# A change to a kernel

A Trainium2 kernel in raw Bass. Each change is traced through the code before it is run; then its result is given, and at the end why.

## The inputs

From the reference program:

~~~python
D_MODEL = 1024
BATCH = 1
SEQ = 512
DEPTH = 2
N_EVEN = (DEPTH + 1) // 2
N_ODD = DEPTH // 2
MEM_LEN = 256
NORM_EPS = 1e-6
MLA_HEADS = 8
MLA_NOPE = 64
MLA_ROPE = 32
MLA_QK = MLA_NOPE + MLA_ROPE
MLA_V = 64
MLA_Q_RANK = 384
MLA_KV_RANK = 256
ROPE_BASE = 10000.0
Q_BLOCK = 128
RW_HEADS = 8
RW_HEAD = 64
RW_DIM = RW_HEADS * RW_HEAD
RW_DECAY_LORA = 64
RW_AAA_LORA = 64
RW_GATE_LORA = 128
RW_LN_EPS = 64e-5
MLA_IN = MLA_Q_RANK + MLA_KV_RANK + MLA_ROPE
RW_IN = 3 * RW_DIM + RW_DECAY_LORA + RW_AAA_LORA + RW_GATE_LORA
EVEN_IN = MLA_IN + RW_IN
EVEN_MIX = MLA_HEADS * MLA_V + RW_DIM
SSM_INNER = 2 * D_MODEL
SSM_HEAD = 64
SSM_HEADS = SSM_INNER // SSM_HEAD
SSM_GROUPS = 4
SSM_STATE = 128
SSM_CONV = 4
SSM_CHUNK = 256
SSM_CONV_DIM = SSM_INNER + 2 * SSM_GROUPS * SSM_STATE
ODD_IN = SSM_INNER + SSM_CONV_DIM + SSM_HEADS
X_HEADS = 4
X_HEAD = 128
X_DIM = X_HEADS * X_HEAD
FFN_HIDDEN = -((-8 * D_MODEL) // (3 * 256)) * 256
CHUNK = 64
HEAD_DIM = 64
H_SPARSE = 8
def setup_inputs(seed=0):
    out = dict(first_inputs(seed))
    for name, value in second_inputs(seed + 1).items():
        if name != "x":
            out[name + "_2"] = value
    return out
def setup_inputs(seed=0):
    import zlib
    import numpy as np
    out = dict(_drawn_inputs(seed))
    spreads = {}
    factors = {'mla_q_norm': 6.497,
     'mla_kv_norm': 4.877,
     'mla_q_hnorm': 6.539,
     'mla_k_hnorm': 7.034,
     'rw_a0': 2.773,
     'rw_ln_b': 4.328,
     'ssm_conv_b': 2.854,
     'xa_norm_x': 6.011,
     'xa_norm_mem': 4.43,
     'xa_q_hnorm': 6.008,
     'xa_k_hnorm': 6.376,
     'mod_b_2': 4.435,
     'norm1_g_2': 7.006,
     'norm2_g_2': 5.481,
     'forget_bias_2': 2.905,
     'conv_b_2': 8.0,
     'final_g_2': 2.729}
    for name, (base, spread) in spreads.items():
        noise = np.random.default_rng([zlib.crc32(name.encode()), seed]).standard_normal(out[name].shape)
        drawn = base * np.exp(spread * noise) if base else spread * noise
        out[name] = jnp.asarray(drawn.astype(out[name].dtype))
    for name, factor in factors.items():
        out[name] = (out[name] * factor).astype(out[name].dtype)
    return out
~~~

## The kernel

This version passes the check below. Parts that the changes do not touch are left out, as marked.

~~~python
from contextlib import ExitStack
import numpy as np
import concourse.bass as bass
from concourse import mybir
F32 = mybir.dt.float32
F32R = mybir.dt.float32r
I32 = mybir.dt.int32
ALU = mybir.AluOpType
ACT = mybir.ActivationFunctionType
AX = mybir.AxisListType.X
ds = bass.ds
P = 128
S = 512
ST = S // P
# ... lines 15 to 17 left out
NEG = -1e30
# ... lines 19 to 24 left out
RT = RW // P
# ... lines 26 to 28 left out
INNER, GROUPS, STATE, SSM_H, CONV = 2048, 4, 128, 32, 4
# ... lines 30 to 33 left out
HD = 64
# ... lines 35 to 52 left out
        self.parts = []
        at = col0
# ... lines 55 to 79 left out
class K:
# ... lines 81 to 90 left out
        self.PS = ctx.enter_context(nc.psum_tensor("banks", [P, 8, 512], F32))
# ... lines 92 to 100 left out
        self.at = 0
# ... lines 102 to 108 left out
    def split_view(self, off, *dims):
        n = int(np.prod(dims))
        if (off, n) not in self.aliases:
            assert off + n <= (A_WORK if off < A_WORK else A_END), (off, dims)
            self.aliases[off, n] = self.nc.alloc_sbuf_tensor_at(f"split_{off}_{n}", [P, n], F32R,
                                                                offset=self.work_base + 4 * (off - A_WORK))
        return self.shaped(self.aliases[off, n][:, 0:n], dims)
# ... lines 116 to 178 left out
    def signals(self, n):
        out, self.free = self.free[:n], self.free[n:]
        return out if n > 1 else out[0]
# ... lines 182 to 186 left out
    def signals(self, st):
        self.rounded = st.signals(1)
# ... lines 189 to 204 left out
class Stream:
# ... lines 206 to 217 left out
        first = jobs[0][0].slice0
# ... lines 219 to 331 left out
    def run(self):
        k = self.k
        with k.stage() as st:
            self.rounded, self.slice_done, self.tile_done, self.step = st.signals(4)
            parts = [*self.opening, *(finish for _job, finish, _hi, _lo in self.jobs), *self.closing]
# ... lines 337 to 364 left out
    flush, rate, after = None, 2, None
    def of(self, stream, job):
        self.stream, self.job = stream, job
    def signals(self, st):
        self.freed = st.signals(1)
# ... lines 370 to 388 left out
    def __init__(self, dst, after=None, flush=None, side=None, beside=None):
        self.dst, self.after, self.flush, self.side, self.beside = dst, after, flush, side, beside
    def signals(self, st):
        self.freed = st.signals(1)
        if self.side:
            self.side.signals(st)
# ... lines 395 to 412 left out
    def __init__(self, T, src, hi, lo, after=None):
        self.T, self.src, self.hi, self.lo, self.after = T, src, hi, lo, after
    def signals(self, st):
        self.rounded, self.halved = st.signals(2)
# ... lines 417 to 433 left out
class Rms:
# ... lines 435 to 446 left out
    def signals(self, st):
        (self.squared, self.summed, self.averaged, self.rooted, self.inverted, self.spread, self.scaled, self.rounded,
         self.halved, self.folded) = st.signals(10)
# ... lines 450 to 480 left out
        self.bank = bank
# ... lines 482 to 531 left out
    def scale(self, dve):
# ... lines 533 to 574 left out
    def signals(self, st):
        self.rms.signals(st)
# ... lines 577 to 593 left out
        self.k, self.rms, self.gate, self.after, self.flush, self.rms_later = k, rms, gate, after, flush, rms_later
        self.ahead, self.rider = ahead, rider
    def signals(self, st):
        self.added = st.signals(1)
        if self.rms:
            self.rms.signals(st)
# ... lines 600 to 663 left out
        self.k, self.out, self.bias, self.x = k, k.mod[l], k.par[:, bc:bc + 48], k.par[:, cc:cc + DT]
        self.slot, self.sum = k.view(slot_at, DT, 512), k.view(sum_at, 512)
        self.W = k.dram["mod_w_2"][l].rearrange("(t p) n -> p t n", p=P)
    def signals(self, st):
        self.first_loaded, self.second_loaded, self.first_used, self.summed, self.made, self.added = st.signals(6)
# ... lines 669 to 745 left out
        self.k, self.T, self.bias = k, T, k.bc[f"forget_bias{l}"].unsqueeze(1).to_broadcast([P, ST, 8])
# ... lines 747 to 749 left out
    def signals(self, st):
        self.step, self.ready, self.bent, self.summed, self.staged, self.turned, self.rounded, self.done = st.signals(8)
# ... lines 752 to 783 left out
        for first in (0, self.LOW):
# ... lines 785 to 803 left out
    def __init__(self, q, k, v, mask, keys, forget=None, number=0):
        self.q, self.k, self.v, self.mask, self.keys, self.forget, self.number = q, k, v, mask, keys, forget, number
class Attend:
    opens = None
    QB, KB, SB, TB, OB = 2, 3, (6, 7), (0, 1), (4, 5)
    def __init__(self, k, heads, scale, work_at, hi, lo, dk, dv, key_tiles, ready, masked=False, idle_first=0):
        self.idle_first = idle_first
        self.k, self.heads, self.scale, self.hi, self.lo, self.ready = k, heads, scale, hi, lo, ready
        self.dk, self.dv, self.key_tiles, self.masked = dk, dv, key_tiles, masked
# ... lines 813 to 820 left out
    def signals(self, st):
        (self.q_turned, self.q_ready, self.k_turned, self.k_ready, self.scored, self.peaked, self.exped, self.p_turned,
         self.p_taken, self.mixed, self.out_done, self.o_turned, self.o_rounded, self.o_ready, self.step) = st.signals(15)
        if self.opens:
            self.opens.signals(st)
# ... lines 826 to 928 left out
    def take_q(self, act, h):
# ... lines 930 to 932 left out
        act.activation(self.qT[h % 2][0:self.dk, :], self.bank(self.QB)[0:self.dk, :], ACT.Copy,
                       scale=-self.scale).then_inc(self.q_ready, 1)
# ... lines 935 to 941 left out
    def exps(self, act, u):
# ... lines 943 to 947 left out
        act.activation(self.prob[u % 2][:, 0:n], src[:, 0:n], ACT.Exp, bias=self.top[:, u % 8:u % 8 + 1],
                       scale=-1.0, accum_out=self.total[:, u % 8:u % 8 + 1]).then_inc(self.exped, 1)
# ... lines 950 to 1044 left out
        self.k, self.heads, self.scale, self.hi, self.lo, self.aside = k, heads, scale, hi, lo, aside
        self.dk = self.dv = HD
        self.key_tiles, self.masked, self.per = (lambda t: t + 1), True, 2
# ... lines 1048 to 1055 left out
    def signals(self, st):
        super().signals(st)
        self.q_rounded, self.k_rounded, self.q_staged, self.k_staged = st.signals(4)
# ... lines 1059 to 1107 left out
        bank, q = self.bank(self.SB[u % 2])[:, 0:n], slice(t * P, (t + 1) * P)
# ... lines 1109 to 1147 left out
    def __init__(self, k, hid_hi, hid_lo, sg_at, rider, rider0, after=None, flush=None):
        self.k, self.hi, self.lo, self.after, self.flush = k, hid_hi, hid_lo, after, flush
        self.sg = k.view(sg_at, 4, S)
        self.rider, self.rider0 = rider, rider0
    def signals(self, st):
        self.bent, self.gated, self.made, self.rounded, self.halved = st.signals(5)
        if self.rider0 == 0:
            self.rider.signals(st)
# ... lines 1156 to 1202 left out
class Convolved(Finish):
    def __init__(self, k, l, tile0, hid_hi, hid_lo, cv_at, sg_at, after=None, flush=None):
        self.k, self.l, self.tile0, self.hi, self.lo, self.after, self.flush = k, l, tile0, hid_hi, hid_lo, after, flush
        self.cv, self.sg = k.view(cv_at, 4, S), k.view(sg_at, 2, S)
    def signals(self, st):
        self.begun, self.tapped, self.bent, self.made, self.rounded, self.halved = st.signals(6)
# ... lines 1209 to 1216 left out
    def scalar(self, act, q, c):
        if c >= 1:
            act.wait_ge(self.halved, 2 * c)
        for j in range(4):
            self.stream.await_tile(act, q, j)
            at = self.column(c, j)
            act.activation(self.cv[:, j, :], self.stream.bank(q, j), ACT.Identity, bias=col(self.k, f"conv_b_2{self.l}", at),
                           scale=col(self.k, f"conv_w_2{self.l}2", at)).then_inc(self.begun, 1)
# ... lines 1225 to 1266 left out
class Mixed(Finish):
    def __init__(self, k, xbc, sg_at, after=None, flush=None, tile0=0, before=None):
        self.tile0, self.before = tile0, before
        self.k, self.xbc, self.sg, self.after, self.flush = k, xbc, k.view(sg_at, 4, S), after, flush
    def signals(self, st):
        self.begun, self.tapped, self.bent, self.made = st.signals(4)
# ... lines 1273 to 1279 left out
    def scalar(self, act, q, c):
        for j in range(4):
# ... lines 1282 to 1284 left out
            act.activation(self.xbc[:, at, :], self.stream.bank(q, j), ACT.Identity, bias=col(self.k, "ssm_conv_b", at),
                           scale=col(self.k, "ssm_conv_w3", at)).then_inc(self.begun, 1)
# ... lines 1287 to 1322 left out
class SiluNormed(Finish):
    SUM, SPREAD = 4, 5
    def __init__(self, k, y, sg_at, norms, after=None, flush=None):
        self.k, self.y, self.sg, self.norms, self.after, self.flush = k, y, k.view(sg_at, 4, S), norms, after, flush
    def signals(self, st):
        self.bent, self.gated, self.made = st.signals(3)
        self.norms[0].signals(st)
        for turn, norm in enumerate(self.norms):
            norm.fold_first(norm.T)
            norm.follow(self.norms[0], turn)
    def await_free(self, eng, c):
        eng.wait_ge(self.gated, 4 * c + 4)
        eng.wait_ge(self.norms[c].scaled, 4 * c + 4)
# ... lines 1336 to 1385 left out
    def __init__(self, G, after=None, flush=None):
        self.G, self.after, self.flush = G, after, flush
    def signals(self, st):
        self.gated = st.signals(1)
# ... lines 1390 to 1398 left out
class MixBranches(Finish):
    def __init__(self, G, first, hi, lo, after=None, flush=None):
        self.G, self.first, self.hi, self.lo, self.after, self.flush = G, first, hi, lo, after, flush
    def signals(self, st):
        self.gated, self.made, self.rounded, self.halved = st.signals(4)
# ... lines 1404 to 1409 left out
    def scalar(self, act, q, c):
# ... lines 1411 to 1413 left out
        for j in range(4):
            n = 4 * c + j
            act.wait_ge(self.made, n + 1)
            act.activation(self.hi(n), self.G[:, n, :], ACT.Copy).then_inc(self.rounded, 1)
            if j % 2:
                yield
    def vector(self, dve, link, q, c):
# ... lines 1421 to 1434 left out
        for j in range(4):
            n = 4 * c + j
            dve.wait_ge(self.rounded, n + 1)
            dve.tensor_tensor(self.lo(n), self.G[:, n, :], self.hi(n), ALU.subtract).then_inc(self.halved, 1)
# ... lines 1439 to 1446 left out
    ins = dve.scalar_tensor_tensor(out=r, in0=t, scalar=1.5, in1=r, op0=ALU.add, op1=ALU.mult)
# ... lines 1448 to 1453 left out
    nc, PS = k.nc, k.PS
# ... lines 1455 to 1504 left out
def setup(k):
    nc, dram, PS = k.nc, k.dram, k.PS
    k.ident, k.ones = k.const(P), k.const(P)
# ... lines 1508 to 1510 left out
    k.upper = k.const(P)
# ... lines 1512 to 1548 left out
    k.pick, k.spread = k.const(ROW), k.const(P)
    k.mu_kept, k.ka_kept = k.const(14), k.const(RT)
    picks = k.view(at_tile(50), P)
# ... lines 1552 to 1554 left out
    at = A_WORK + n_tiles * P + ST * D
# ... lines 1556 to 1560 left out
    with k.stage() as st:
# ... lines 1562 to 1574 left out
        def _(sp):
# ... lines 1576 to 1582 left out
            for dst, name in ((k.dt_bias, "ssm_dt_bias"), (k.a_neg, "ssm_a_log")):
                sp.dma_start(dst[0:SSM_H, :], dram[name][0].rearrange("(p a) -> p a", a=1)).then_inc(small_in, 16)
# ... lines 1585 to 1588 left out
        def _(act):
# ... lines 1590 to 1605 left out
            act.activation(k.a_neg[0:SSM_H, :], k.a_neg[0:SSM_H, :], ACT.Exp).then_inc(sin_ready, 1)
# ... lines 1607 to 1640 left out
        def _(pe):
# ... lines 1642 to 1653 left out
            for t in range(n_tiles):
                pe.wait_ge(taken, n - 3)
                pe.transpose(PS[:, n % 4, 0:P], staging[:, t, :], k.ident).then_inc(turned, 1)
# ... lines 1657 to 1659 left out
            pe.transpose(PS[:, n % 4, 0:P], picks, k.ident).then_inc(turned, 1)
# ... lines 1661 to 1665 left out
        def _(dve):
# ... lines 1667 to 1674 left out
            dve.tensor_copy(k.pick, picks[:, 0:ROW]).then_inc(picked, 1)
# ... lines 1676 to 1713 left out
            dve.tensor_copy(k.spread, PS[:, n % 4, 0:P]).then_inc(taken, 1)
# ... lines 1715 to 1747 left out
    def __init__(self, k, at=A_WORK):
        self.k, self.at = k, at
# ... lines 1750 to 1763 left out
        at, self.half = self.half + S // 2, None
        return self.k.view(at, a, b)
class MemHalves:
# ... lines 1767 to 1771 left out
    def signals(self, st):
        self.scaled, self.rounded, self.halved = st.signals(3)
    def more(self, block):
        pass
    def scalar(self, act, q, c):
        for _ in range(self.idle):
            yield
        for t in range(DT):
            act.wait_ge(self.scaled, t + 1)
            act.activation(self.hi(t), self.tmp[:, t % 3, :], ACT.Copy).then_inc(self.rounded, 1)
            yield
    def vector(self, dve, link, q, c):
        for _ in range(self.idle):
            yield
        for t in range(DT + 1):
            if t < DT:
                if t >= 3:
                    dve.wait_ge(self.halved, t - 2)
                dve.tensor_scalar(self.tmp[:, t % 3, :], self.k.memT[:, t, :], col(self.k, f"xa_norm_mem{self.l}", t), None,
                                  ALU.mult).then_inc(self.scaled, 1)
            if t >= 1:
                dve.wait_ge(self.rounded, t)
                dve.tensor_tensor(self.lo(t - 1), self.tmp[:, (t - 1) % 3, :], self.hi(t - 1),
                                  ALU.subtract).then_inc(self.halved, 1)
# ... lines 1796 to 1808 left out
    def signals(self, st):
        self.averaged, self.rooted, self.normed = st.signals(3)
# ... lines 1811 to 1831 left out
class QueryRoots:
# ... lines 1833 to 1839 left out
    def signals(self, st):
        self.summed, self.rooted = st.signals(2)
# ... lines 1842 to 1849 left out
    def vector(self, dve, link, c, taken):
# ... lines 1851 to 1855 left out
        dve.tensor_tensor(sum_, self.rv, self.rest.unsqueeze(2).to_broadcast(self.shape), ALU.add).then_inc(self.summed, 1)
# ... lines 1857 to 1863 left out
class CrossAttend(Attend):
# ... lines 1865 to 1869 left out
    def signals(self, st):
        super().signals(st)
        self.low = st.signals(1)
# ... lines 1873 to 1877 left out
        at = t * len(self.heads) + h
# ... lines 1879 to 1892 left out
    def take_q(self, act, h):
# ... lines 1894 to 1896 left out
        act.activation(self.qT[h % 2][0:self.dk, :], self.bank(self.QB)[0:self.dk, :], ACT.Copy).then_inc(self.q_ready, 1)
# ... lines 1898 to 1900 left out
    def exps(self, act, u):
# ... lines 1902 to 1905 left out
        act.activation(self.prob[u % 2][:, 0:n], self.bank(self.SB[u % 2])[:, 0:n], ACT.Exp, bias=self.top[:, u % 8:u % 8 + 1],
                       scale=self.root(u), accum_out=self.total[:, u % 8:u % 8 + 1]).then_inc(self.exped, 1)
# ... lines 1908 to 1919 left out
def cross_attention(k, plan, l, name, out_halves, opening, squares_at, rows_at, spare_at, halves_at, mem_at, mem_halves_at,
# ... lines 1921 to 1947 left out
    if l == 0:
# ... lines 1949 to 1952 left out
        mixed = Mixed(k, xbc, SCRATCH_AT + 7 * S, after=rms_next, flush=0)
# ... lines 1954 to 1965 left out
SCRATCH_AT = SG_AT + 4 * S
# ... lines 1967 to 2001 left out
def at_tile(n):
    return A_WORK + n * S
# ... lines 2004 to 2062 left out
class Latents(Finish):
    def __init__(self, k, c, rope, k_rope, after, q_norm, kv_norm, memory):
        self.k, self.c, self.rope, self.k_rope, self.after, self.memory = k, c, rope, k_rope, after, memory
        self.q_norm, self.kv_norm = q_norm, kv_norm
    def signals(self, st):
        self.freed, self.rope_taken, self.rope_turned, self.rope_ready = st.signals(4)
        self.q_norm.signals(st)
        self.kv_norm.signals(st)
    def await_free(self, eng, c):
        eng.wait_ge(self.freed, c + 1)
        if c == 1:
            eng.wait_ge(self.kv_norm.scaled, 2)
            eng.wait_ge(self.rope_ready, 1)
    def tensor(self, pe, c, t):
# ... lines 2077 to 2080 left out
        if c == 1 and t == 2:
            pe.wait_ge(self.memory.scaled, DT // 2)
# ... lines 2083 to 2092 left out
    def sum_kv(self, pe):
        pe.wait_ge(self.q_norm.scaled, 3)
# ... lines 2095 to 2098 left out
    def scalar(self, act, q, c):
        norm, first = (self.q_norm, 0) if c == 0 else (self.kv_norm, 3)
# ... lines 2101 to 2106 left out
        if c == 0:
            self.stream.await_tile(act, q, 3)
            act.activation(self.rope, self.stream.bank(q, 3)[0:ROPE, :], ACT.Copy).then_inc(self.rope_taken, 1)
# ... lines 2110 to 2126 left out
        self.q, self.squares, self.latents, self.after = q, squares, latents, after
    def signals(self, st):
        self.squared = st.signals(1)
# ... lines 2130 to 2145 left out
class KeysValues(Finish):
    def __init__(self, kk, v, squares, after):
        self.kk, self.squares, self.after = kk, squares, after
        self.heads = kk.rearrange("p t (h d) -> p t h d", d=QK)
        self.v = v.rearrange("p t (h d) -> p t h d", d=V_MLA)
    def signals(self, st):
        self.taken, self.squared = st.signals(2)
    def await_free(self, eng, c):
        eng.wait_ge(self.taken, 4 * c + 4)
    def scalar(self, act, q, c):
        heads = slice(4 * c, 4 * c + 4)
        for t in range(ST):
# ... lines 2158 to 2160 left out
            act.activation(self.v[:, t, heads, :], bank[:, :, NOPE:], ACT.Copy).then_inc(self.taken, 1)
# ... lines 2162 to 2171 left out
class MemNorm:
# ... lines 2173 to 2181 left out
    def signals(self, st):
        self.turned, self.squared, self.summed, self.averaged, self.rooted, self.laid, self.spread, self.scaled = st.signals(8)
# ... lines 2184 to 2203 left out
    def spread_roots(self, pe):
        rows = self.k.PS[:, 6, MEM:2 * MEM]
        for m in range(MT):
            pe.wait_ge(self.laid, m + 1)
            ins = pe.matmul(rows[:, m * P:(m + 1) * P], self.k.ones, self.diagonal[:, m, :], start=True, stop=True)
        ins.then_inc(self.spread, 1)
# ... lines 2210 to 2224 left out
    def vector(self, dve, link):
# ... lines 2226 to 2232 left out
        for m in range(MT):
            dve.tensor_scalar(self.diagonal[:, m, :], k.ident, self.root[:, m:m + 1], None, ALU.mult).then_inc(self.laid, 1)
        yield
        yield
        dve.wait_ge(self.spread, 1)
        rows = k.PS[:, 6, MEM:2 * MEM].unsqueeze(1).to_broadcast([P, 2, MEM])
        for i in range(4):
            v = k.memT[:, 2 * i:2 * i + 2, :]
            dve.tensor_tensor(v, v, rows, ALU.mult).then_inc(self.scaled, 1)
            if i % 2:
                yield
class HeadPrep:
# ... lines 2245 to 2253 left out
    def signals(self, st):
        self.memory.signals(st)
        self.rope_spread, self.reduced, self.averaged, self.logged, self.rooted, self.normed = st.signals(6)
    def more(self, block):
        pass
    def scalar(self, act, q, c):
        yield from self.memory.scalar(act)
        for n in range(2):
# ... lines 2262 to 2266 left out
            act.activation(self.root[:, n, :], self.root[:, n, :], ACT.Exp, scale=-0.5).then_inc(self.rooted, 1)
# ... lines 2268 to 2324 left out
class Shifted(Finish):
    def __init__(self, k, p, tiles, bend=False):
        self.k, self.p, self.tiles, self.bend = k, p, tiles, bend
    def signals(self, st):
        self.begun, self.shifted = st.signals(2)
# ... lines 2330 to 2333 left out
    def scalar(self, act, q, c):
        for j, t in enumerate(self.tiles[c]):
            self.stream.await_tile(act, q, j)
            act.activation(self.p[:, t, :], self.stream.bank(q, j), ACT.Identity,
                           scale=self.k.mu_kept[:, t:t + 1]).then_inc(self.begun, 1)
# ... lines 2339 to 2360 left out
class RwkvPrep:
# ... lines 2362 to 2366 left out
        def signals(self, st):
            pass
# ... lines 2369 to 2378 left out
        self.k, self.p, self.first = k, p, RwkvPrep.First(self)
# ... lines 2380 to 2386 left out
    def signals(self, st):
        (self.loaded, self.squared, self.summed, self.averaged, self.logged, self.rooted, self.refined, self.made, self.taken,
         self.scanned, self.less, self.mixed, self.used, self.spread, self.placed, self.bonus_made, self.bonus_summed,
         self.bonus_taken, self.first_e, self.second_e, self.third_e, self.g_made) = st.signals(22)
# ... lines 2391 to 2394 left out
    def tensor(self, pe, c, t):
        k, PS = self.k, self.k.PS
# ... lines 2397 to 2412 left out
        if (c, t) == (0, 5):
            pe.wait_ge(self.refined, 1)
            for i in range(RT):
                pe.wait_ge(self.taken, RT + i + 1)
                pe.matmul(PS[:, self.BANKS[i], :], self.row(k.spread, i), self.row(self.root, i), start=True,
                          stop=True).then_inc(self.spread, 1)
# ... lines 2419 to 2430 left out
    def directions(self, act):
# ... lines 2432 to 2435 left out
        for t in range(RT):
            act.activation(self.c[:, t, :], self.kx[:, t, :], ACT.Square, scale=col(self.k, "rw_k_k", t)).then_inc(self.squared, 1)
        for t in range(RT):
            act.activation(self.kk[:, t, :], self.kx[:, t, :], ACT.Identity,
                           scale=col(self.k, "rw_k_k", t)).then_inc(self.squared, 1)
        yield
    def scalar(self, act, q, c):
        k, PS = self.k, self.k.PS
        for n in range(2 * RT):
            t = n % RT
            act.wait_ge(self.made, n + 1)
            dst, bias = (self.lw, "rw_w0") if n < RT else (self.a, "rw_a0")
            act.activation(dst[:, t, :], PS[:, self.BANKS[t], :], ACT.Sigmoid, bias=col(k, bias, t)).then_inc(self.taken, 1)
# ... lines 2449 to 2453 left out
        act.activation(self.root, self.t, ACT.Exp, scale=-0.5).then_inc(self.rooted, 1)
# ... lines 2455 to 2457 left out
        for t in range(RT):
            if t >= 2:
                act.wait_ge(self.used, t - 1)
            act.activation(self.mixes[t % 2], self.a[:, t, :], ACT.Identity, scale=col(k, "rw_k_a", t),
                           bias=k.ka_kept[:, t:t + 1]).then_inc(self.mixed, 1)
        yield
        for t in range(RT):
            act.wait_ge(self.less, t + 1)
            act.activation(self.lw[:, t, :], self.lw[:, t, :], ACT.Exp, scale=-self.E05).then_inc(self.third_e, 1)
            if t % 2:
                yield
        for n, t in enumerate((0, 3, 1, 2)):
# ... lines 2470 to 2473 left out
            act.activation(self.e[t], self.c[:, t, :], ACT.Exp, scale=-self.E05).then_inc(self.first_e, 1)
            act.wait_ge(self.first_e, n + 1)
            act.activation(self.c[:, t, :], self.c[:, t, :], ACT.Exp, scale=self.E05).then_inc(self.second_e, 1)
# ... lines 2477 to 2487 left out
    def vector(self, dve, link, _q, _c):
        k, PS = self.k, self.k.PS
# ... lines 2490 to 2495 left out
        for t in range(RT):
            dve.wait_ge(self.taken, t + 1)
            dve.tensor_tensor_scan(self.c[:, t, :], self.mixes[0], self.lw[:, t, :], 0.0, ALU.mult, ALU.add).then_inc(self.scanned, 1)
            if t >= 1:
                dve.wait_ge(self.scanned, t)
                dve.tensor_tensor(self.lw[:, t - 1, :], self.c[:, t - 1, :], self.lw[:, t - 1, :],
                                  ALU.subtract).then_inc(self.less, 1)
# ... lines 2503 to 2505 left out
        dve.tensor_tensor(self.lw[:, RT - 1, :], self.c[:, RT - 1, :], self.lw[:, RT - 1, :], ALU.subtract).then_inc(self.less, 1)
# ... lines 2507 to 2510 left out
        for t in range(RT):
            dve.wait_ge(self.mixed, t + 1)
            dve.tensor_tensor(self.kx[:, t, :], self.kx[:, t, :], self.mixes[t % 2], ALU.mult).then_inc(self.used, 1)
        yield
        for t in range(RT):
            dve.wait_ge(self.spread, t + 1)
# ... lines 2517 to 2551 left out
class RwkvOut:
# ... lines 2553 to 2557 left out
    def signals(self, st):
        (self.summed, self.centered, self.squared, self.var_summed, self.averaged, self.logged, self.rooted, self.refined,
         self.bonus_spread, self.bonus_used, self.spread, self.ready, self.rounded, self.halved) = st.signals(14)
# ... lines 2561 to 2569 left out
    def await_high(self, pe, t):
# ... lines 2571 to 2583 left out
        if t == 3:
            pe.wait_ge(self.refined, 1)
            for i in range(RT):
                pe.wait_ge(self.bonus_used, i + 1)
                pe.matmul(self.bank(i), self.row(k.spread, i), self.row(self.root, i), start=True,
                          stop=True).then_inc(self.spread, 1)
# ... lines 2590 to 2594 left out
    def scalar(self, act, q, c):
# ... lines 2596 to 2601 left out
        act.activation(self.root, self.t, ACT.Exp, scale=-0.5).then_inc(self.rooted, 1)
# ... lines 2603 to 2605 left out
        for t in range(RT):
            act.wait_ge(self.ready, t + 1)
            act.activation(self.hi(t), self.y[:, t, :], ACT.Copy).then_inc(self.rounded, 1)
            yield
    def vector(self, dve, link, q, c):
# ... lines 2611 to 2628 left out
        def rest(t):
            dve.wait_ge(self.rounded, t + 1)
            dve.tensor_tensor(self.lo(t), y[:, t, :], self.hi(t), ALU.subtract).then_inc(self.halved, 1)
        for t in range(RT):
            dve.wait_ge(self.spread, t + 1)
# ... lines 2634 to 2642 left out
def recurrence(k, ka, kb, kk, kr, kv, lam, y, places, both):
    nc, PS = k.nc, k.PS
# ... lines 2645 to 2698 left out
    def masked(m):
        return m.unsqueeze(1).to_broadcast([P, NP, CH])
    with k.stage() as st:
# ... lines 2702 to 2845 left out
        def _(act):
# ... lines 2847 to 2849 left out
            def copy(c, name, dst, src):
                need(act, c, made_list, made, name)
                order.append((name, c))
                act.activation(dst, src, ACT.Copy).then_inc(copied, 1)
            def next_c(c, n, x):
                need(act, c, made_list, made, f"M{n}.{x}")
                order.append((f"C{n}.{x}", c))
                act.activation(INVERSE[x][:, :, c_of(n + 1)], bank(4 * x + 1 + n % 2, LAST if n % 2 else FIRST),
                               ACT.Copy).then_inc(copied, 1)
# ... lines 2859 to 2878 left out
        def _(dve):
# ... lines 2880 to 2928 left out
            for mask, whole in ((BELOW, k.below), (ABOVE, k.above), (UPTO, k.upto)):
                for half in HALVES:
                    dve.tensor_copy(mask[half], whole[half, half]).then_inc(stacked, 1)
# ... lines 2932 to 2975 left out
class Steps(Finish):
    def __init__(self, k, dt, tmp, cum, spread, rest_at, rounded_at, after=None, flush=None):
        self.k, self.after, self.flush, self.spread_with = k, after, flush, spread
        self.dt, self.tmp, self.cum = (v[0:SSM_H, :] for v in (dt, tmp, cum))
        self.low, self.rounded = k.view(rest_at, S)[0:SSM_H, :], k.split_view(rounded_at, S)[0:SSM_H, :]
    def signals(self, st):
        self.freed, self.begun, self.bent = st.signals(3)
    def scalar(self, act, q, c):
        yield
        yield
        for n, function in enumerate((ACT.Exp, ACT.Ln)):
# ... lines 2987 to 2990 left out
    def vector(self, dve, link, q, c):
        k, dt, tmp, cum = self.k, self.dt, self.tmp, self.cum
        self.stream.await_tile(dve, q, 0)
        dve.tensor_scalar(dt, self.stream.bank(q, 0)[0:SSM_H, :], k.dt_bias[0:SSM_H, :], None, ALU.add).then_inc(self.freed, 1)
# ... lines 2995 to 2998 left out
        yield
        dve.wait_ge(self.bent, 1)
        dve.tensor_scalar(tmp, tmp, 1.0, None, ALU.add).then_inc(self.begun, 1)
        yield
        dve.wait_ge(self.bent, 2)
        link(dve.tensor_tensor(dt, tmp, dt, ALU.add))
        link(dve.tensor_scalar(tmp, dt, k.a_neg[0:SSM_H, :], None, ALU.mult))
        yield
# ... lines 3007 to 3013 stand in the diff
        yield
        link(dve.tensor_scalar(rounded, low, 1.0, None, ALU.mult))
        dve.tensor_scalar(parts[32:64, :], low, 1.0, None, ALU.mult)
        yield
        link(dve.tensor_tensor(low, low, rounded, ALU.subtract))
        dve.tensor_scalar(parts[64:96, :], low, 1.0, None, ALU.mult)
        yield
        for i in range(3):
            dve.tensor_scalar(picks[i * 32:i * 32 + 32, :], k.ident[0:SSM_H, 0:SSM_H], 1.0, None, ALU.mult)
# ... lines 3023 to 3036 stand in the diff
    xbc = k.view(A_WORK, XBC // P, S)
    halves = odd_halves(k)
    split = Halves(DT, lambda t: k.H[:, t, :], *halves)
    his, lo = [k.split_view(at, 8, S) for at in (A_H, W(40))], k.split_view(A_WORK, INNER // P, S)
    y = (lambda t: his[t // 8][:, t % 8, :]), (lambda t: lo[:, t, :])
    def norm(g):
        return Rms(k, 4, lambda t: xbc[:, 4 * g + t, :], lambda t: col(k, "ssm_gnorm", 4 * g + t),
# ... lines 3044 to 3048 left out
def state_space(k):
    nc, PS = k.nc, k.PS
    W = at_tile
    HG, NH, PAIRS = SSM_H // GROUPS, SSM_H, SSM_H // 2
# ... lines 3053 to 3055 left out
    cb = [k.view(W(32 + i), S) for i in range(2)]
    dec = [k.view(W(34 + i), S) for i in range(4)]
    b_tok = k.view(W(38), 3, P)
    ends = k.view(W(38) + 3 * P, P)
    xw, state = k.view(W(50), 3, S), k.view(W(43), 3, S)
    faded, mid = k.view(W(46), S), k.view(W(39), S)
    between = k.view(W(47), 4, 3 * P)
# ... lines 3063 to 3069 stand in the diff
    to_end, fade = weights[:, 0:96], weights[:, 96:160]
    AUX, LAY = (5, 6, 7), (0, 1)
    with k.stage() as st:
        (step, prepared, bowed, scanned, ended, x_turned, x_taken, b_turned, b_taken, cb_made, cb_taken, weighed, grown, stated,
         passed, mixed_in, scaled, sinced, factored, raised, paired, laid, spread, decayed, masked, mixed, finished,
         added) = st.signals(28)
        turns_of, kinds = {}, {"X": (x_turned, x_taken), "B": (b_turned, b_taken), "CB": (cb_made, cb_taken), "ST": (grown, stated),
                               "SP": (sinced, factored), "IN": (mixed_in, scaled)}
        order, count = [], {}
        def plan_aux(n, kind, g, c):
            count[kind] = count.get(kind, 0) + 1
            turns_of.setdefault(n, []).append((kind, g, c, len(order), count[kind]))
            order.append((kind, count[kind]))
        for t in range(ST):
            plan_aux(-1, "X", 0, t)
        plan_aux(-1, "B", 0, 0)
        plan_aux(-1, "CB", 0, 0)
        for g in range(GROUPS):
            n = g * HG
            for c in range(3):
                plan_aux(n + c, "ST", g, c)
            for c, turn in enumerate((3, 4, 6, 7)):
# ... lines 3092 to 3096 left out
                if turn == 6 and g + 1 < GROUPS:
                    plan_aux(n + 6, "B", g + 1, 0)
                    plan_aux(n + 6, "CB", g + 1, 0)
# ... lines 3100 to 3111 left out
        def _(pe):
            def aux(kind, g, c, n, i):
                bank = PS[:, AUX[n % 3], :]
                if n >= 3:
                    before, j = order[n - 3]
                    pe.wait_ge(kinds[before][1], j)
                if kind == "X":
                    for t in range(4):
                        m = pe.transpose(bank[:, t * P:(t + 1) * P], xbc[:, 4 * g + t, c * P:(c + 1) * P], k.ident)
                elif kind == "B":
                    for t in range(3):
                        m = pe.transpose(bank[:, t * P:(t + 1) * P], xbc[:, 16 + g, t * P:(t + 1) * P], k.ident)
                elif kind == "CB":
                    for t in range(ST):
                        m = pe.matmul(bank[:, t * P:(t + 1) * P], xbc[:, 16 + g, t * P:(t + 1) * P], c_tile(g, t), start=True,
                                      stop=True)
                elif kind == "ST":
                    pe.wait_ge(b_taken, g + 1)
                    pe.wait_ge(weighed, 3 * g + c + 1)
                    m = pe.matmul(bank, b_tok[:, c, :], xw[:, c, :], start=True, stop=True)
                elif kind == "SP":
                    pe.wait_ge(laid, 1)
                    pe.wait_ge(paired, g + 1)
                    pair = pairs[g % 2][:, 2 * c:2 * c + 2, :].rearrange("p h d -> p (h d)")
                    m = pe.matmul(bank[:, 0:3 * P], pair, since_parts, start=True, stop=True)
                else:
                    pe.wait_ge(stated, 3 * g + 3)
                    for t in range(3):
                        m = pe.matmul(bank[:, t * P:(t + 1) * P], state[:, t, c * P:(c + 1) * P], c_tile(g, t + 1),
                                      start=True, stop=True)
                m.then_inc(kinds[kind][0], 1)
# ... lines 3143 to 3150 stand in the diff
                for n in (2 * q, 2 * q + 1):
                    pe.wait_ge(masked, n + 1)
                for t in range(ST):
                    for n in (2 * q, 2 * q + 1):
                        half, at = slice(n % 2 * 64, n % 2 * 64 + 64), n % HG * 64
                        m = pe.matmul(y_bank(q)[half, t * P:(t + 1) * P], xt[n // HG % 2][:, t, at:at + 64],
                                      dec[n % 4][:, t * P:(t + 1) * P], start=t == 0, stop=t == ST - 1)
                        if t == ST - 1:
                            m.then_inc(mixed, 1)
            for i, src in enumerate((dt, cum)):
                for t in range(ST):
                    m = pe.transpose(PS[:, 3 + i, t * SSM_H:(t + 1) * SSM_H], src[0:SSM_H, t * P:(t + 1) * P],
                                     k.ident[0:SSM_H, 0:SSM_H])
# ... lines 3164 to 3166 left out
            for piece in turns_of[-1]:
                aux(*piece)
# ... lines 3169 to 3171 left out
            for n in range(NH):
                if n + 2 < NH:
                    spread_sums(n + 2)
                for piece in turns_of.get(n, ()):
                    aux(*piece)
                if n % 2:
                    mix(n // 2)
        @st.block.scalar
        def _(act):
            def aux(kind, g, c, n, i):
                bank = PS[:, AUX[n % 3], :]
                if kind == "B":
                    act.wait_ge(b_turned, i)
# ... lines 3185 to 3195 stand in the diff
                        act.wait_ge(mixed_in, 4 * g)
                        act.wait_ge(passed, 2 * g)
                    act.activation(state[:, 0, :], bank, ACT.Copy).then_inc(stated, 1)
                elif kind == "SP":
                    act.wait_ge(sinced, i)
                    if g >= 1:
                        act.wait_ge(added, 4 * (g - 1) + c + 1)
                    act.activation(between[:, c, :], bank[:, 0:3 * P], ACT.Copy).then_inc(factored, 1)
            def decays(n):
                act.wait_ge(spread, n + 1)
                if n >= 4:
                    act.wait_ge(mixed, n - 3)
                for t in range(ST):
                    at = slice(t * P, (t + 1) * P)
                    ins = act.activation(dec[n % 4][:, at], PS[:, n % 2, at], ACT.Exp, bias=cum_tok[:, t * SSM_H + n:t * SSM_H + n + 1])
                ins.then_inc(decayed, 1)
            act.wait_ge(prepared, 1)
            decays(0)
            def lay_pairs(g):
                if g >= 2:
                    act.wait_ge(sinced, 4 * (g - 1))
                ones = picks[:, g * HG:(g + 1) * HG].unsqueeze(2).to_broadcast([P, HG, 64])
                act.activation(pairs[g % 2], ones, ACT.Copy).then_inc(paired, 1)
            act.wait_ge(prepared, 2)
            act.activation(weights, weights, ACT.Exp).then_inc(bowed, 1)
            for piece in turns_of[-1]:
                aux(*piece)
# ... lines 3223 to 3225 left out
            act.activation(since, since, ACT.Exp).then_inc(raised, 1)
            for n in range(NH):
                if n + 2 < NH:
                    decays(n + 2)
                if n % HG == 0 and n:
                    lay_pairs(n // HG)
                for piece in turns_of.get(n, ()):
                    aux(*piece)
        @st.block.gpsimd
        def _(pool):
            for g in range(GROUPS):
                for c in range(3):
# ... lines 3238 to 3242 left out
                    pool.tensor_tensor(heads(xw[:, c, :], HG), heads(xt[g % 2][:, c, :], HG), of_group(to_end, c, g),
                                       ALU.mult).then_inc(weighed, 1)
                for c in range(2):
# ... lines 3246 to 3249 left out
                    pool.tensor_tensor(heads(dst, HG), heads(state[:, c, :], HG), of_group(fade, c, g),
                                       ALU.mult).then_inc(passed, 1)
                for q in range(4 * (g - 1), 4 * g) if g >= 1 else ():
                    pool.wait_ge(scaled, q + 1)
                    pool.wait_ge(finished, q + 1)
                    add_states(pool, q).then_inc(added, 1)
        @st.block.vector
        def _(dve):
            link = Link(dve, step)
            def aux(kind, g, c, n, i):
                bank = PS[:, AUX[n % 3], :]
                if kind == "X":
                    dve.wait_ge(x_turned, i)
                    if g >= 2:
                        dve.wait_ge(mixed, (g - 1) * HG)
# ... lines 3265 to 3270 stand in the diff
                    if g >= 1:
                        dve.wait_ge(mixed_in, 4 * g)
                    dve.tensor_tensor(state[:, c, :], bank, (faded, mid)[c - 1], ALU.add).then_inc(stated, 1)
                elif kind == "IN":
                    dve.wait_ge(factored, i)
                    dve.wait_ge(mixed_in, i)
                    dve.tensor_tensor(between[:, c, :], bank[:, 0:3 * P], between[:, c, :], ALU.mult).then_inc(scaled, 1)
# ... lines 3278 to 3284 stand in the diff
                dve.scalar_tensor_tensor(out=y, in0=y, scalar=k.dcol[:, q:q + 1], in1=y_bank(q), op0=ALU.mult,
                                         op1=ALU.add).then_inc(finished, 1)
            def lay_since(n):
                if n == 0:
                    rest = k.upper[96:P, :].unsqueeze(1).to_broadcast([P - 96, 3, P])
                    dve.tensor_scalar(since_parts[96:P, :].rearrange("p (t n) -> p t n", n=P), rest, 0.0, None, ALU.mult)
                    dve.wait_ge(raised, 1)
                    link(dve.tensor_scalar(since_parts[0:32, :], since, 1.0, None, ALU.mult))
                    link(dve.tensor_tensor(since_low, since, since_parts[0:32, :], ALU.subtract))
                    link(dve.tensor_scalar(since_rounded, since_low, 1.0, None, ALU.mult))
                else:
                    dve.tensor_scalar(since_parts[32:64, :], since_low, 1.0, None, ALU.mult)
                    link(dve.tensor_tensor(since_low, since_low, since_rounded, ALU.subtract))
                    dve.tensor_scalar(since_parts[64:96, :], since_low, 1.0, None, ALU.mult).then_inc(laid, 1)
            dve.tensor_copy(ends, k.ident[:, P - 1:P].to_broadcast([P, P]))
# ... lines 3300 to 3302 left out
            dve.tensor_scalar(cum_tok, PS[:, 4, 0:P], -1.0, None, ALU.mult).then_inc(prepared, 1)
# ... lines 3304 to 3306 left out
            for piece in first[0:3]:
                aux(*piece)
            dve.wait_ge(ended, 1)
            link(dve.tensor_copy(end, PS[:, 2, 0:P]))
            dve.tensor_tensor(to_end, cum_tok[:, 0:96], end[:, 0:96], ALU.subtract)
            dve.tensor_tensor(fade, end[:, 0:64], end[:, 32:96], ALU.subtract).then_inc(prepared, 1)
            starts = cum[0:SSM_H, P - 1:S - 1].rearrange("p (t n) -> p t n", n=P)[:, :, 0:1]
# ... lines 3314 to 3319 stand in the diff
                    mask_head(n + 1)
                for piece in turns_of.get(n, ()):
                    aux(*piece)
                if n % 2 == 0 and n:
                    out(n // 2 - 1)
                if n in LAY:
                    lay_since(n)
                if n // HG == GROUPS - 1 and n % HG in (3, 5, 7):
                    q = n // 2 - 1
                    dve.wait_ge(scaled, q + 1)
                    dve.wait_ge(finished, q + 1)
# ... lines 3331 to 3333 left out
            dve.wait_ge(scaled, q + 1)
# ... lines 3335 to 3338 left out
            dve.wait_ge(mixed, NH)
# ... lines 3340 to 3354 left out
def gains(dve, link, k, l):
    parts = []
# ... lines 3357 to 3359 left out
    for gain, scale, _norm in parts:
# ... lines 3361 to 3369 left out
        self.k, self.T, self.at = k, T, at
    def signals(self, st):
        pass
# ... lines 3373 to 3377 left out
        for first, heads in self.DONE.get(c, ()):
# ... lines 3379 to 3426 left out
class IndexScores:
# ... lines 3428 to 3438 left out
    def signals(self, st):
        self.doubled, self.turned, self.k_up, self.q_up, self.scored, self.bent, self.added, self.ready = st.signals(8)
# ... lines 3441 to 3445 left out
        first = sum(self.PASSES[:t])
# ... lines 3447 to 3476 left out
    def take_q(self, act, i):
        act.wait_ge(self.turned, i + 2)
        act.activation(self.qT[i], self.bank(i), ACT.Copy).then_inc(self.q_up, 1)
    def scalar(self, act, q, c):
# ... lines 3481 to 3484 left out
        for t in range(1, self.LAST):
            for n, h, q in self.batch(t):
                act.wait_ge(self.scored, n + 1)
                if n >= 4:
                    act.wait_ge(self.added, n - 3)
                act.activation(self.rel[n % 4][:, 0:(q + 1) * P], self.bank(n)[:, 0:(q + 1) * P], ACT.Relu,
                               scale=HD ** -0.5).then_inc(self.bent, 1)
            if t == self.LAST - 1:
                act.wait_ge(self.added, len(self.UNITS))
# ... lines 3494 to 3500 left out
    def vector(self, dve, link, q, c):
# ... lines 3502 to 3505 left out
        for n, (h, t) in enumerate(self.UNITS):
            dve.wait_ge(self.bent, n + 1)
            if n % 2:
                dve.wait_ge(self.added, n)
            seen = self.score[:, t, 0:(t + 1) * P]
            dve.scalar_tensor_tensor(out=seen, in0=self.rel[n % 4][:, 0:(t + 1) * P],
                                     scalar=self.T[:, t, OFF_WI + h:OFF_WI + h + 1], in1=seen, op0=ALU.mult,
                                     op1=ALU.add).then_inc(self.added, 1)
        if self.gains_of is not None:
            gains(dve, link, self.k, self.gains_of)
        dve.wait_ge(self.added, len(self.UNITS))
# ... lines 3517 to 3520 left out
    def signals(self, st):
        pass
# ... lines 3523 to 3535 left out
    def signals(self, st):
        pass
# ... lines 3538 to 3583 left out
class Out:
# ... lines 3585 to 3587 left out
    def signals(self, st):
        self.turned, self.taken, self.stored = st.signals(3)
# ... lines 3590 to 3597 left out
    def tensor(self, pe):
        for f in range(DT):
            pe.wait_ge(self.rms.scaled, f + 1)
# ... lines 3601 to 3605 left out
    def scalar(self, act, q, c):
        for f in range(DT):
            act.wait_ge(self.turned, f + 1)
            act.activation(self.y[:, :, f * P:(f + 1) * P], self.bank(f).rearrange("p (t n) -> p t n", n=P),
                           ACT.Copy).then_inc(self.taken, 1)
# ... lines 3611 to 3631 left out
~~~

## The check

Each version is built for the chip and then run in the instruction-level simulator with its race detector on. The run must end, and the outputs must be finite and agree with the reference within bounds. A version can fail by a data race, a semaphore race, a deadlock, NaN or inf, wrong values, a read of memory that it has not written, or a refusal by the build. The simulator fills memory that was never written with NaN and refuses most reads of bytes that still belong to an earlier tile. The race detector takes semaphore waits and drains, with what follows from them, as order. Queue order serves between TensorE's matmuls and transposes, except in the row-tile case below; on another engine it does not order a compute instruction's write after an earlier compute instruction's read, whatever the distance. It also counts as data races, when nothing orders them, two engines on one PSUM bank and 32-partition quadrant, reads included; two matmuls from different row tiles of one tiling mode into one bank and quadrant; and two Pool instructions in which different Q7 cores both read or both write the same 16 partitions, the cores being counted from each operand's start partition. A wait on an engine's compute instruction covers its earlier compute instructions. Most reads of SBUF or PSUM bytes last written under another tensor's name are refused, padding included.

## Change 1, to the kernel above

~~~diff
--- before.py
+++ after.py
@@ -3007,7 +3007,7 @@
         link(dve.memset(cum, 1.0))
         link(dve.tensor_tensor_scan(cum, cum, tmp, 0.0, ALU.mult, ALU.add))
         yield
-        mask, parts, ident, picks = self.spread_with
+        parts, picks = self.spread_with
         low, rounded = self.low, self.rounded
         link(dve.tensor_scalar(parts[0:32, :], cum, 1.0, None, ALU.mult))
         link(dve.tensor_tensor(low, cum, parts[0:32, :], ALU.subtract))
@@ -3023,14 +3023,11 @@
         zero = k.upper[96:P, :].unsqueeze(1).to_broadcast([P - 96, ST, P])
         dve.tensor_scalar(picks[96:P, :], k.upper[96:P, 0:SSM_H], 0.0, None, ALU.mult)
         dve.tensor_scalar(parts[96:P, :].rearrange("p (t n) -> p t n", n=P), zero, 0.0, None, ALU.mult)
-        dve.tensor_scalar(ident, k.ident, 1.0, None, ALU.mult)
-        dve.tensor_scalar(mask, k.upper.unsqueeze(1).to_broadcast([P, ST, P]), 1.0, -NEG, ALU.subtract, ALU.mult)
         yield
 def odd_steps(k):
     return k.view(at_tile(58), S), k.view(at_tile(59), S), k.view(HALVES_AT - S, S)
 def odd_spread(k):
-    return (k.split_view(at_tile(41), ST, P), k.split_view(at_tile(40), S), k.split_view(at_tile(42), P),
-            k.split_view(at_tile(42) + P, SSM_H))
+    return k.split_view(at_tile(40), S), k.split_view(at_tile(42) + P, SSM_H)
 def odd(k, plan):
     state_space(k)
     W = at_tile
@@ -3063,7 +3060,7 @@
     since, since_parts = k.view(W(58), 3 * P)[0:SSM_H, :], k.split_view(W(57), 3 * P)
     since_low, since_rounded = k.view(W(55) + 160, 3 * P)[0:SSM_H, :], k.split_view(W(55) + 544, 3 * P)[0:SSM_H, :]
     pairs = [k.split_view(at, HG, 64) for at in (W(53), W(59))]
-    mask, parts, ident, picks = odd_spread(k)
+    parts, picks = odd_spread(k)
     small = k.view(W(54), 3, P)
     dt_tok, cum_tok, end = (small[:, i, :] for i in range(3))
     weights = k.view(W(55), 5 * SSM_H)
@@ -3143,8 +3140,8 @@
             def spread_sums(n):
                 if n >= 2:
                     pe.wait_ge(decayed, n - 1)
-                pe.matmul(PS[:, n % 2, :], picks[:, n:n + 1].to_broadcast([P, P]), parts, start=True, stop=False)
-                pe.matmul(PS[:, n % 2, :], ident, mask.rearrange("p t n -> p (t n)"), start=False, stop=True).then_inc(spread, 1)
+                pe.matmul(PS[:, n % 2, :], picks[:, n:n + 1].to_broadcast([P, P]), parts, start=True,
+                          stop=True).then_inc(spread, 1)
             def mix(q):
                 if q >= 3:
                     pe.wait_ge(finished, q - 2)
@@ -3185,11 +3182,6 @@
                     if g >= 1:
                         act.wait_ge(grown, 3 * g)
                     act.activation(b_tok.rearrange("p t n -> p (t n)"), bank[:, 0:3 * P], ACT.Copy).then_inc(b_taken, 1)
-                elif kind == "CB":
-                    act.wait_ge(cb_made, i)
-                    if g >= 2:
-                        act.wait_ge(masked, (g - 1) * HG)
-                    act.activation(cb[g % 2], bank, ACT.Copy).then_inc(cb_taken, 1)
                 elif kind == "ST" and c == 0:
                     act.wait_ge(grown, i)
                     if g >= 1:
@@ -3265,6 +3257,12 @@
                         dve.wait_ge(weighed, 3 * (g - 1))
                     dve.tensor_tensor(heads(xt[g % 2][:, c, :], HG), heads(bank, HG), of_group(dt_tok, c, g),
                                       ALU.mult).then_inc(x_taken, 1)
+                elif kind == "CB":
+                    dve.wait_ge(cb_made, i)
+                    if g >= 2:
+                        dve.wait_ge(masked, (g - 1) * HG)
+                    dve.tensor_tensor(cb[g % 2].rearrange("p (t n) -> p t n", n=P), bank.rearrange("p (t n) -> p t n", n=P),
+                                      k.upper.unsqueeze(1).to_broadcast([P, ST, P]), ALU.mult).then_inc(cb_taken, 1)
                 elif kind == "ST" and c > 0:
                     dve.wait_ge(grown, i)
                     dve.wait_ge(passed, 2 * g + c)
@@ -3278,7 +3276,8 @@
             def mask_head(n):
                 dve.wait_ge(decayed, n + 1)
                 dve.wait_ge(cb_taken, n // HG + 1)
-                dve.tensor_tensor(dec[n % 4], dec[n % 4], cb[n // HG % 2], ALU.mult).then_inc(masked, 1)
+                dve.scalar_tensor_tensor(out=dec[n % 4], in0=dec[n % 4], scalar=1.0, in1=cb[n // HG % 2], op0=ALU.min,
+                                         op1=ALU.mult).then_inc(masked, 1)
             def out(q):
                 dve.wait_ge(mixed, 2 * q + 2)
                 y = xbc[:, q, :]
@@ -3314,6 +3313,7 @@
             dve.tensor_tensor(since.rearrange("p (t n) -> p t n", n=P), cum[0:SSM_H, P:S].rearrange("p (t n) -> p t n", n=P),
                               starts.to_broadcast([SSM_H, 3, P]), ALU.subtract).then_inc(prepared, 1)
             aux(*first[3])
+            aux(*first[5])
             mask_head(0)
             for n in range(NH):
                 if n + 1 < NH:
~~~

### Trace

1. The hunks in order.
- `Steps.vector`, first hunk: unpacks two buffers, `parts` and `picks`, instead of four.
- `Steps.vector`, second hunk: drops the DVE writes of `ident` (tile 42) and `mask` (tile 41).
- `odd_spread`: returns `parts` (tile 40, 512 columns) and `picks` (tile 42 + 128, 32 columns), same offsets.
- `state_space` unpack: two names.
- `spread_sums`: one matmul into bank `n % 2` with `start=True, stop=True`, then `spread`.
- Scalar `aux`: the CB branch goes, with its waits on `cb_made` and `masked`.
- Vector `aux`: a CB branch that multiplies the bank by `k.upper` and increments `cb_taken`.
- `mask_head`: `min(dec, 1.0) * cb`.
- DVE opening: `aux(*first[5])` after `aux(*first[3])`.

2. Do the remaining operands of `spread_sums` have writers under the same names? `picks` has its rows 0:96 written by the loop over `i` and rows 96:P by the zeroing line. `parts` has 0:32, 32:64, 64:96 and 96:P written, all in `Steps`. `split_view` keys its alias by `(off, n)`, and both offsets and sizes are unchanged, so `state_space` reads the same tensor names. The construction of `Steps` is left out; it takes one `spread` argument.

3. Does a reader of `mask` or `ident` remain? The printed users were the second matmul and the two writes, all removed. Other transposes use `k.ident`, a different constant.

4. PSUM accumulation in banks 0 and 1. One matmul with `start=True` overwrites 512 fp32, one bank. Reuse of bank `n % 2` waits for `decayed >= n-1`, the exp of head n-2. For n=2 that is `decayed >= 1`; for n=31 it is 30. Unchanged.

5. Does the multiplicative mask match the additive one? Before, `(upper - 1) * 1e30` gave 0 where upper is 1 and -1e30 where it is 0, broadcast over t. Now cb is multiplied by the same `k.upper` with the same `[P, ST, P]` broadcast. Both index partition j and column i within block t, and the CB matmul lays its output out as block t at `t*P`. The kept entries agree and the others become exactly 0 in cb.

6. What does `dec` hold at masked places? `decays` computes exp(cum_i - cum_j). With cum falling along the sequence, i < j gives a positive exponent, up to the fall over 128 steps. Above about 88 fp32 exp overflows to inf. Then inf times 0 would be NaN, which the new line prevents: `scalar=1.0 ... op0=ALU.min, op1=ALU.mult` makes it min(inf, 1) = 1, and 1 * 0 = 0. At kept entries the true factor is at most 1, so the clamp alters only rounding on the diagonal. `dec` is read by PE only after `masked`. The inf, if it occurs, lives only in SBUF between `decayed` and `masked`. The draws of `ssm_a_log` and `ssm_dt_bias` are left out, so its occurrence cannot be settled; ordinary decay rates make it plausible. The stated requirement is finite outputs, yet a finiteness test on each instruction would stop it here.

7. Opening order of the aux pieces: X0, X1, X2, X3, B, CB have indices 0 to 5, on banks 5, 6, 7, 5, 6, 7. `first[5]` is therefore CB. PE issues CB after `x_taken >= 3`, which DVE meets with `first[0:3]`. DVE then waits `cb_made >= 1`, and PE needs nothing later from DVE to reach it: X3 needs `x_taken` 1 and B needs 2. The next PE user of bank 7 is index 8, ST c=2, and it waits `cb_taken >= 1`. `mask_head(0)` waits the same count, after `first[5]` in program order. No cycle.

8. The later CBs. At n=6 DVE has run `mask_head(7)`, then handles CB for g=1, with no masked wait. At n=7 `mask_head(8)` waits `cb_taken >= 2`, already issued. At n=14, CB for g=2 rewrites `cb[0]` after `masked >= 8`; DVE has issued masks up to head 15. At n=22, g=3 waits `masked >= 16`, with 24 issued. Every such self-wait refers to an earlier instruction.

9. Could PE be stuck before CB at n=14? Its mix(6) at n=13 needs `masked >= 14`, from `mask_head(13)` in DVE iteration 12, and `finished >= 4`, from out(3) in iteration 8. `spread_sums(16)` needs `decayed >= 15`, from ACT iteration 12. `decays(14)` there needs `mixed >= 11`, from mix(5), whose masks end at `mask_head(11)`. The bank wait names the piece three earlier in one shared plan. Some planning lines are left out, but both engines walk the same `turns_of`. No cycle appears in the printed lines.

10. Which orders went with the ACT waits? `masked` and `cb_made` guarded the cb rewrite and the bank read; both waits stand in the DVE branch. Other ACT writes carry their own: `dec` waits `mixed`, `b_tok` waits `grown`, `state[:, 0, :]` waits `mixed_in` and `passed`, `between` waits `added`, and `pairs` waits `sinced`. A few lines before `raised` are left out.

11. Which orders did others draw from ACT's `cb_taken`? DVE reads of `dec` wait `decayed`, of `faded` and `mid` wait `passed`, of `since` wait `raised`. PE reads of `b_tok` wait `b_taken`. PE's bank reuse still waits for the engine that now drains the bank. The cb tiles are read only by DVE, whose read after write is covered by `dve.wait_ge(cb_taken, n // HG + 1)`.

12. Operand legality. The CB multiply has one PSUM input, one SBUF input and an fp32 SBUF output; the Trainium skill allows VectorE one tensor input from PSUM. The shapes are `[P, 4, 128]` on all three. The `min` form has two SBUF inputs starting at partition 0 and an immediate scalar. No bank is shared: DVE reads bank 5, 6 or 7 while PE writes another until `cb_taken`.

13. Weighing. Synchronization, names, layout and PSUM use all close. The riskiest new access is the unmasked exp, whose possible overflow is closed for the output by `op0=ALU.min` ahead of the multiply by zero. What remains is an intermediate inf being rejected in itself, so a failure would most likely be E at the ACT exp. The forecast is a pass by a modest margin.

Verdict before the run: it passes the check (chance of passing: 60 in 100).

### Result

The version produced NaN or inf.

~~~text
NonfiniteError: dt.float32@banks_set:[[4096, 128], [1, 128]]_acted has 1537 nonfinite elements, 9.381103515625%
~~~

## Trying a fix

Step 6 found this fault. `banks`, the 4096 pitch and the 128 columns fit one block of `PS[:, n % 2, at]` in `decays`; 1537 of 16384 elements is 9.381 %. The clamp must precede `ACT.Exp`: a Relu with bias `cum_j` supplies it on ACT.

~~~diff
--- before.py
+++ after.py
@@ -3063,4 +3063,5 @@
     parts, picks = odd_spread(k)
     small = k.view(W(54), 3, P)
+    cum_up = k.view(W(42), P)
     dt_tok, cum_tok, end = (small[:, i, :] for i in range(3))
     weights = k.view(W(55), 5 * SSM_H)
@@ -3140,5 +3141,5 @@
             def spread_sums(n):
                 if n >= 2:
-                    pe.wait_ge(decayed, n - 1)
+                    pe.wait_ge(decayed, 2 * n - 3)
                 pe.matmul(PS[:, n % 2, :], picks[:, n:n + 1].to_broadcast([P, P]), parts, start=True,
                           stop=True).then_inc(spread, 1)
@@ -3200,6 +3201,9 @@
                 for t in range(ST):
                     at = slice(t * P, (t + 1) * P)
-                    ins = act.activation(dec[n % 4][:, at], PS[:, n % 2, at], ACT.Exp, bias=cum_tok[:, t * SSM_H + n:t * SSM_H + n + 1])
+                    ins = act.activation(dec[n % 4][:, at], PS[:, n % 2, at], ACT.Relu,
+                                         bias=cum_up[:, t * SSM_H + n:t * SSM_H + n + 1], scale=-1.0)
                 ins.then_inc(decayed, 1)
+                act.wait_ge(decayed, 2 * n + 1)
+                act.activation(dec[n % 4], dec[n % 4], ACT.Exp, scale=-1.0).then_inc(decayed, 1)
             act.wait_ge(prepared, 1)
             decays(0)
@@ -3275,5 +3279,5 @@
                     dve.tensor_tensor(between[:, c, :], bank[:, 0:3 * P], between[:, c, :], ALU.mult).then_inc(scaled, 1)
             def mask_head(n):
-                dve.wait_ge(decayed, n + 1)
+                dve.wait_ge(decayed, 2 * n + 2)
                 dve.wait_ge(cb_taken, n // HG + 1)
                 dve.scalar_tensor_tensor(out=dec[n % 4], in0=dec[n % 4], scalar=1.0, in1=cb[n // HG % 2], op0=ALU.min,
@@ -3300,4 +3304,5 @@
             dve.tensor_copy(dt_tok, PS[:, 3, 0:P]).then_inc(step, 1)
             dve.wait_ge(scanned, 2)
+            dve.tensor_copy(cum_up, PS[:, 4, 0:P])
             dve.tensor_scalar(cum_tok, PS[:, 4, 0:P], -1.0, None, ALU.mult).then_inc(prepared, 1)
             dve.wait_ge(step, 1)
~~~

Relu leaves max(cum_j - cum_i, 0), so Exp of its negative stays within 0 to 1, and masked entries meet a zero in `cb`. `cum_up` takes the 128 columns that `ident` gave up, and `prepared` covers its write. `decayed` now counts two per head: 2n - 3 frees the bank, 2n + 2 admits `mask_head`. A wait on `decayed` in a left-out line, or another user of tile 42, is the main risk; both are unlikely. Chance of passing: 86 in 100.

The patched version passed the check.

The run confirms that the bounded input removes the inf, and that the doubled `decayed` counts and `cum_up` on tile 42 pass; the forecast's "both are unlikely" guessed at left-out lines. The patched version was not run on a chip. The patch cures the overflow and keeps the change, less 128 freed columns and with one more activation per head. "The clamp must precede" is too narrow: any bound that keeps the exp's input below overflow serves. `op0=ALU.min` in `mask_head` is now redundant.

## Why change 1 failed

The result of an activation has to be finite in itself: the check lists "NaN or inf" as a failure, and the run shows that it looks at intermediate results, not only at outputs. Before the change the second matmul of `spread_sums` added -1e30 wherever `k.upper` is 0, so the exp at those places gave 0.

By the code's arithmetic a chip would compute min(inf, 1) · 0 = 0, so likely only the checker objects (not run).

The trace in hindsight. Step 6 found the right line and the right overflow, then let it go: "The stated requirement is finite outputs". That gave the demand on outputs more weight than the separate failure "NaN or inf", although the same step noted that a finiteness test on each instruction would stop the kernel here. Step 13 named an intermediate inf at the ACT exp as the most likely failure, yet forecast a pass; `op0=ALU.min` closes the risk for the output alone, since it follows the offending instruction.

Step 6 was right that the left-out draws do not settle whether the exp overflows, and it called the overflow plausible. The scale could be read: `tensor_tensor_scan` sums dt times `a_neg` over the whole sequence, and an average fall of only 0.7 per step crosses 88 within one 128-step block.

The bank, semaphore and ordering counts in steps 4 and 7 to 11 hold. The patched version's pass showed no second fault behind the overflow.

To carry over. When a mask moves from before an exp to after it, bound the exp's input at the masked places if it can overflow there. A later min or multiply by zero does not help if the check rejects inf in the activation's own result.
